# A change to a kernel

A Trainium2 kernel in raw Bass. Each change is traced through the code before it is run; then its result is given, and at the end why.

## The inputs

From the reference program:

~~~python
D_MODEL = 1024
BATCH = 1
SEQ = 128
DEPTH = 1
DEC_BATCH = 1
DEC_SEQ = 1024
PAST_LEN = 128
GRID_W = 64
D_MIX = D_MODEL
D_HY = D_MIX // 2
D_ML = D_MIX - D_HY
ML_HEADS = 4
ML_HD = D_ML // ML_HEADS
CHUNK = 128
HY_BANDS = 16
HY_EMB = 2 * HY_BANDS + 1
HY_FFN = 64
HY_DECAY_TARGET = 1e-2
HY_FAST_DECAY_PCT = 0.3
HY_SLOW_DECAY_PCT = 1.5
HY_MIN_DECAY = math.log(HY_DECAY_TARGET) / HY_SLOW_DECAY_PCT
HY_MAX_DECAY = math.log(HY_DECAY_TARGET) / HY_FAST_DECAY_PCT
D_FF = 2816
N_GATES = 4 * ML_HEADS
N_IN = 3 * D_HY + 4 * D_ML + N_GATES
N_MOD = 6 * D_MODEL
EPS = 1e-6
F32 = jnp.float32
kernel_name = 'hyena_mlstm_prefix_diffusion_step'
~~~

The reference program's inputs, by name, type and shape:

~~~text
x_prompt: float32 [1, 128, 1024]
x_sample: float32 [1, 1024, 1024]
state_mlstm_C: float32 [1, 1, 2, 4, 128, 128]
state_mlstm_n: float32 [1, 1, 2, 4, 128]
state_mlstm_m: float32 [1, 1, 2, 4]
c: float32 [1, 1024]
c_ctx: float32 [1024]
ada_w: float32 [1, 1024, 6144]
ada_b: float32 [1, 6144]
norm_mix_w: float32 [1, 1024]
w_in: float32 [1, 1024, 3600]
b_gate: float32 [1, 16]
hy_conv_w: float32 [1, 3, 1536]
hy_conv_b: float32 [1, 1536]
hy_filt_w1: float32 [1, 33, 64]
hy_filt_b1: float32 [1, 64]
hy_filt_w2: float32 [1, 64, 64]
hy_filt_b2: float32 [1, 64]
hy_filt_w3: float32 [1, 64, 64]
hy_filt_b3: float32 [1, 64]
hy_filt_w4: float32 [1, 64, 1024]
hy_freq: float32 [1, 64]
hy_bias: float32 [1, 512]
ml_conv_w: float32 [1, 3, 1024]
ml_conv_b: float32 [1, 1024]
ml_norm_w: float32 [1, 512]
w_out: float32 [1, 1024, 1024]
norm_ffn_w: float32 [1, 1024]
ffn_w_up: float32 [1, 1024, 5632]
ffn_conv_w: float32 [1, 3, 3, 5632]
ffn_conv_b: float32 [1, 5632]
ffn_w_down: float32 [1, 2816, 1024]
final_norm_w: float32 [1024]
~~~

## The kernel

This version passes the check below. Parts that the changes do not touch are left out, as marked.

~~~python
import math
from contextlib import ExitStack
import numpy as np
import concourse.bass as bass
from concourse import mybir
F32 = mybir.dt.float32
F32R = mybir.dt.float32r
ALU = mybir.AluOpType
ACT = mybir.ActivationFunctionType
P = 128
D = 1024
KD = D // P
# ... lines 13 to 16 left out
DH = 512
CH = DH // P
HEADS, HD = 4, 128
DFF = 2816
JF = DFF // P
QOFF, KOFF, VOFF, OOFF, GOFF = 3 * DH, 4 * DH, 5 * DH, 6 * DH, 7 * DH
W_IN_UNITS = [DH, DH + 256, 2 * DH, 2 * DH + 256, 0, 256] + [QOFF + 256 * i for i in range(8)]
EPS = 1e-6
UNIT = 2048
NT = T // P
ROWS = 64
PA = {}
at = 0
for name, n in (("ada_b", 48), ("norm_mix_w", 8), ("norm_ffn_w", 8), ("final_norm_w", 8),
                ("hy_conv_b", 12), ("hy_bias", 4), ("ml_conv_b", 8), ("ml_norm_w", 4)):
    PA[name] = at
# ... lines 33 to 42 left out
    step = np.arange(n, dtype=np.float32) / np.float32(n - 1)
# ... lines 44 to 55 left out
def constants():
# ... lines 57 to 80 left out
    tt = np.arange(P)[:, None]
# ... lines 82 to 88 left out
    ident = np.eye(P)
# ... lines 90 to 102 left out
class Chain:
    def __init__(self, eng, sem):
        self.eng, self.sem, self.n = eng, sem, 0
    def do(self, ins):
        self.n += 1
        ins.then_inc(self.sem, 1)
        self.eng.wait_ge(self.sem, self.n)
class WeightRing:
    def __init__(self, nc, ph, mem, used_at, ahead=0, first=0):
        self.nc, self.mem, self.ahead, self.first = nc, mem, ahead, first
# ... lines 113 to 124 left out
    def load(self, sp, u, src, view=None):
# ... lines 126 to 129 left out
    def split_hi(self, act, u, n=UNIT):
# ... lines 131 to 133 left out
        self.nc.scalar.activation(self.hi(u)[:, 0:n], self.raw(u)[:, 0:n], ACT.Copy).then_inc(self.hi_done, 1)
# ... lines 135 to 141 left out
def load_w_in(sp, ring, io, u, at):
    c0 = W_IN_UNITS[u]
    ring.load(sp, at, io["w_in"][0, :, c0:c0 + 256].rearrange("(k p) c -> p k c", p=P), lambda r: cols(r, 256))
def load_forward(sp, ring, io, u, at=0):
# ... lines 146 to 151 left out
def load_w_out(sp, ring, io, u, at=0):
    ring.load(sp, at + u, io["w_out"][0, :, 256 * u:256 * u + 256].rearrange("(k p) c -> p k c", p=P), lambda r: cols(r, 256))
def cols(u, width):
    return u.rearrange("p (k c) -> p k c", c=width)
def product(nc, banks, w_hi, w_lo, x_hi, x_lo, chunks, first=True, last=True):
    ins = None
    for n, k in enumerate(chunks):
        wh, wl = w_hi(k), w_lo(k)
        begin, end = first and n == 0, last and n == len(chunks) - 1
        for i, out in enumerate(banks):
            ins = nc.tensor.matmul(out, wh, x_hi(k, i), start=begin, stop=False)
        for i, out in enumerate(banks):
            ins = nc.tensor.matmul(out, wh, x_lo(k, i), start=False, stop=False)
        for i, out in enumerate(banks):
            ins = nc.tensor.matmul(out, wl, x_hi(k, i), start=False, stop=end)
# ... lines 167 to 186 left out
    def sb(self, name, shape, dt=F32, side="left"):
        return self.ctx.enter_context(self.nc.sbuf_tensor(f"{self.name}_{name}", shape, dt, side=side))
    def sem(self, name):
        self.sems.append(self.sem_ctx.enter_context(self.nc.semaphore(f"{self.name}_{name}")))
        return self.sems[-1]
# ... lines 192 to 196 left out
        self.nc, self.io = nc, io
# ... lines 198 to 240 left out
FULL = 6
# ... lines 242 to 244 left out
def project_and_hyena(nc, io, mem, dram, x, h_hi, h_lo, stage, first_memory):
# ... lines 246 to 268 left out
    with Phase(nc, "proj") as ph:
        ps, par = mem["psum"], mem["par"]
# ... lines 271 to 321 left out
        NQ = QOFF // P
        units = W_IN_UNITS
        items = []
        for u, c0 in enumerate(units):
# ... lines 326 to 401 left out
        def constant_raw(h):
            if h == 0:
                return mem["w_raw"][:, 1, 0:4 * P]
            return mem["w_raw"][:, 1, UNIT // 2 * ((h - 1) % 2):UNIT // 2 * ((h - 1) % 2) + UNIT // 2]
        def constant_width(h):
            return 4 * P if h == 0 else UNIT // 2
        def constant_loads(h):
            return 1 if h == 0 else 2 + (h - 1) // 2
        INVERSE = ((1, 2 * P), (0, UNIT), (1, UNIT), (0, UNIT), (1, UNIT))
        blk = ph.block()
        @blk.sync
        def _(sp):
# ... lines 414 to 418 left out
            def store(n):
# ... lines 420 to 422 left out
                if k == "tokens":
                    sp.wait_ge(evac, count(n, "tokens", "gates"))
                    c0 = units[u]
                    name, off = ("v", c0 - VOFF) if c0 < OOFF else ("o", c0 - OOFF)
# ... lines 427 to 437 left out
                dst = dram[k][b % CH]
                sp.dma_start(dst[:, 0:LS], src[:, 0:LS]).then_inc(sem, 16)
                sp.dma_start(dst[:, LS:T], src[:, PROMPT]).then_inc(sem, 16)
            def load_spectrum(kt):
                if kt < 0:
                    sp.wait_ge(gated, CH)
# ... lines 444 to 462 left out
            def load_y(g):
# ... lines 464 to 470 left out
                p, c = (g - 1) // CH, (g - 1) % CH
# ... lines 472 to 486 left out
            for n in range(len(items)):
                u = items[n][2]
                if n == first_item(u):
                    if u + 2 < len(units):
                        weights_ready(sp, u + 1 if u else 0)
                        c0 = units[u + 2]
                        sp.dma_start(cols(raw(u + 2), 256), io["w_in"][0, :, c0:c0 + 256].rearrange("(k p) c -> p k c", p=P))\
# ... lines 494 to 542 left out
                if n == 31:
# ... lines 544 to 546 left out
                    for i in range(2):
                        sp.dma_start(cols(mem["w_raw"][:, i, :], 256), io["w_out"][0, :, 256 * i:256 * i + 256]
# ... lines 549 to 552 left out
            sp.wait_ge(y_out, 16 * CH)
# ... lines 554 to 593 left out
        def _(pe):
            def norm_chunk(n):
# ... lines 596 to 598 left out
                for i, t in enumerate(GROUPS[g]):
                    last = nc.tensor.transpose(ps[:, 6 + n % 2, i * P:(i + 1) * P], x[:, t, k * P:(k + 1) * P], mem["ident"][:])
# ... lines 601 to 606 left out
            def weights(n):
                u, c = items[n][2], P * (items[n][1] % 2)
                wh, wl = cols(mem["w_hi"][:, u % 2, :], 256), cols(mem["w_lo"][:, u % 2, :], 256)
# ... lines 610 to 624 left out
            def turn(c):
# ... lines 626 to 628 left out
                for j in range(8):
                    s0 = (j // 4) + 256 * (j % 4)
                    last = nc.tensor.transpose(ps[:, 6 + j // 4, (j % 4) * P:(j % 4 + 1) * P], hv_stage(c)[:, s0:s0 + 255:2],
                                               mem["ident"][:])
                last.then_inc(v_turned, 1)
            def turn_prompt(c):
                pe.wait_ge(v_lo_done, 2 * c + 1)
                nc.tensor.transpose(ps[:, 6, 0:P], hv_stage(c)[:, PROMPT], mem["ident"][:]).then_inc(v_turned, 1)
            def sums(h):
                pe.wait_ge(c_lo_done, h + 1)
                if h == 0:
                    pe.wait_ge(v_lo_done, 2 * CH)
# ... lines 641 to 648 left out
            def transform_back(g):
                pe.wait_ge(y_lo_done, g + 1)
                pe.wait_ge(i_lo_done, 1 if g == 0 else 3 if g <= CH else 5)
                if g == 0:
                    pe.wait_ge(read, 9)
                elif g >= 2:
                    if g - 2 <= CH:
                        pe.wait_ge(kept, g - 1)
                    else:
                        pe.wait_ge(finished, g - 2 - CH)
                if g == 0:
                    yh, yl = (a[:].rearrange("p (t c) -> p t c", c=DH) for a in (y_hi, y_lo))
                    for c in range(CH):
# ... lines 662 to 683 left out
            for n in range(2, len(items)):
# ... lines 685 to 697 left out
                wh, wl = cols(mem["w_hi"][:, u % 2, :], 256), cols(mem["w_lo"][:, u % 2, :], 256)
# ... lines 699 to 706 left out
        def taps_of(n):
            b = items[n][1]
            w, bias, width, j = ("hy_conv_w", "hy_conv_b", 12, b) if b < NQ else ("ml_conv_w", "ml_conv_b", 8, b - NQ)
            return [par[:, PA[w] + width * t + j:PA[w] + width * t + j + 1] for t in range(3)], par[:, PA[bias] + j:PA[bias] + j + 1]
        @blk.scalar
        def _(act):
            def split_unit_hi(u):
                if u >= 2:
                    act.wait_ge(loaded, 16 * (u - 1))
                nc.scalar.activation(mem["w_hi"][:, u % 2, :], raw(u), ACT.Copy).then_inc(w_hi_done, 1)
            for n in range(CHUNKS):
                g, k = n // KD, n % KD
                act.wait_ge(full_done, n + 1)
                nc.scalar.activation(columns(h_hi[:, k, :], g), chunk(n), ACT.Copy).then_inc(hi_done, 1)
# ... lines 721 to 723 left out
            nc.scalar.activation(gh[:], gw[:], ACT.Copy).then_inc(gw_hi, 1)
            act.wait_ge(turned, CHUNKS)
            def split_constants_hi(h):
# ... lines 727 to 730 left out
                nc.scalar.activation(c_hi[:, 0:n], constant_raw(h), ACT.Copy).then_inc(c_hi_done, 1)
            def split_inverse_hi(e):
# ... lines 733 to 736 left out
                elif e >= 2:
                    act.wait_ge(back, 1 if e == 2 else 1 + CH)
                slot, n = INVERSE[e]
                nc.scalar.activation(i_hi[:, slot, 0:n], mem["w_raw"][:, 1, 0:n], ACT.Copy).then_inc(i_hi_done, 1)
            def split_y_hi(g):
# ... lines 742 to 744 left out
                nc.scalar.activation(y_hi[:], y_raw[:], ACT.Copy).then_inc(y_hi_done, 1)
            def convolution(n, i):
                what, j = part_at(n, i)
                if what in ("turn", "turn_prompt"):
                    step = 2 * j + (what == "turn_prompt")
                    act.wait_ge(v_turned, step + 1)
                    cut = slice(j * P, (j + 1) * P)
                    if what == "turn":
                        src = ps[:, 6:8, :].rearrange("p b (t c) -> p (b t) c", c=P)
                        nc.scalar.activation(v_hi[:, 0:8, cut], src, ACT.Copy).then_inc(v_hi_done, 1)
                    else:
                        nc.scalar.activation(v_hi[:, 8, cut], ps[:, 6, 0:P], ACT.Copy).then_inc(v_hi_done, 1)
                        if j == CH - 1:
# ... lines 758 to 760 left out
                elif what == "sums":
# ... lines 762 to 766 left out
                    nc.scalar.activation(vs[:, 2 * (j % 2) + 1, :], ps[:, 7, :], ACT.Copy).then_inc(odd, 1)
                    if j < 7:
                        split_constants_hi(j + 2)
                elif what == "back":
                    act.wait_ge(back, j + 1)
                    if j == 0:
                        nc.scalar.activation(conv_p[:], ps[:, 6, :], ACT.Copy).then_inc(kept, 1)
                    elif j <= CH:
                        nc.scalar.activation(even[:, j - 1, :], ps[:, 6 + j % 2, :], ACT.Copy).then_inc(kept, 1)
                    if 1 <= j < 2 * CH:
                        split_y_hi(j + 1)
                    if j == CH:
# ... lines 779 to 790 left out
            for n in range(len(items)):
# ... lines 792 to 803 left out
                if k == "gates":
                    out = product_at(n)
                    nc.scalar.activation(mem["gates"][:, 0:LS], out[:, 0:LS], ACT.Identity, bias=gb[:, 0:1])
                    nc.scalar.activation(mem["gates"][:, LS:T], out[:, PROMPT], ACT.Identity, bias=gb[:, 0:1]).then_inc(evac, 1)
                elif k == "tokens":
                    wait_stage_free(act, n)
                    slot = ps[:, 3 * (n % 2):3 * (n % 2) + 3, 0:256]
                    nc.scalar.activation(stage_of(n)[:, 0:768].rearrange("p (t c) -> p t c", c=256), slot,
                                         ACT.Copy if units[u] < OOFF else ACT.Sigmoid).then_inc(evac, 1)
                else:
                    w, bias = taps_of(n)
                    if k != "x1":
                        wait_stage_free(act, n)
                    nc.scalar.activation(target(n), product_at(n), ACT.Identity, scale=w[1], bias=bias).then_inc(center_done, 1)
# ... lines 818 to 824 left out
            nc.scalar.activation(mem["w_hi"][:, 0, :], mem["w_raw"][:, 0, :], ACT.Copy).then_inc(w_out_hi, 1)
        @blk.vector
        def _(dve):
# ... lines 828 to 834 left out
            for n in range(CHUNKS):
# ... lines 836 to 841 left out
                for a, z, j in parts:
                    ins = nc.vector.tensor_scalar(full[:, n % FULL, a:z], ps[:, 6 + n % 2, a:z], mem["gain_mix"][:, k, j:j + 1],
                                                  mem["mod"][:, k, j:j + 1], ALU.mult, ALU.add)
                ins.then_inc(full_done, 1)
# ... lines 846 to 914 left out
            def finish(c):
                gain, gain_p = mem["filter_gain"][:, c:c + 1], mem["filter_gain"][:, CH + c:CH + c + 1]
                dve.wait_ge(v_in, 32 * (c + 1))
                step.do(nc.vector.tensor_scalar_mul(value[:], value[:], par[:, PA["hy_bias"] + c:PA["hy_bias"] + c + 1]))
                dve.wait_ge(kept, 1 + CH)
# ... lines 920 to 922 left out
                dve.wait_ge(back, 2 + CH + c)
                step.do(stt(out=value[:, 1:LS:2], in0=ps[:, 6 + (1 + CH + c) % 2, :], scalar=gain, in1=value[:, 1:LS:2],
                            op0=ALU.mult, op1=ALU.add))
                tt(x0[:], value[:], x0[:], ALU.mult).then_inc(finished, 1)
            def convolution(n, i):
                what, j = part_at(n, i)
                if what in ("turn", "turn_prompt"):
                    dve.wait_ge(v_hi_done, 2 * j + 1 + (what == "turn_prompt"))
                    cut = slice(j * P, (j + 1) * P)
# ... lines 932 to 943 left out
                elif what == "back":
                    if 1 <= j < 2 * CH:
                        split_y_lo(j + 1)
                    if j == CH:
                        split_inverse_lo(3)
                    if j > CH:
                        finish(j - 1 - CH)
# ... lines 951 to 961 left out
            for n in range(len(items)):
# ... lines 963 to 977 left out
                if k == "hv":
                    dve.wait_ge(conved, c)
                    tt(out, out, x1[:, items[n][1] - 2 * CH, :], ALU.mult).then_inc(gated, 1)
                convolution(n, 2)
TWO_PI_PARTS = (6.28125, 0.0019350051879882812, 3.019916050561733e-07)
ROUND = 12582912.0
# ... lines 984 to 997 stand in the diff
        vec = mem["par"][:, PA["filter_vec"]:PA["filter_vec"] + 4]
        h = ph.sb("h", [P, FW])
# ... lines 1000 to 1008 left out
        absum = ph.sb("absum", [P, 2, DH])
        norm = ph.sb("norm", [P, 2 * CH])
# ... lines 1011 to 1018 left out
        ada_in = [ph.sem(f"ada_in{i}") for i in range(RING)]
        forward_in = [ph.sem(f"forward_in{i}") for i in range(2)]
        forward_hi = ph.sem("forward_hi")
        forward_lo = ph.sem("forward_lo")
        par_t = ph.sem("params_transposed")
# ... lines 1024 to 1030 stand in the diff
        sin_done = ph.sem("sin_done")
        w4_done = ph.sem("w4_sums_done")
        w4_split = ph.sem("w4_split")
        h_split = ph.sem("h_split")
# ... lines 1035 to 1039 left out
        sized = ph.sem("sizes_done")
        accumulated = ph.sem("sizes_accumulated")
        norm_mm = ph.sem("norm_product")
        step_sem = ph.sem("dve_step")
        ps, par = mem["psum"], mem["par"]
        ADA_BANK = 6
        row_place = {1: (4, 0), 0: (5, 0), 2: (5, 1), 3: (5, 2), 4: (5, 3), 5: (4, 1)}
        small = [(io["ada_b"].rearrange("l (b p) -> (l b) p", p=P), PA["ada_b"], 48)]
        for n in ("norm_mix_w", "norm_ffn_w", "hy_conv_b", "hy_bias", "ml_conv_b", "ml_norm_w"):
            small.append((io[n].rearrange("l (b p) -> (l b) p", p=P), PA[n], io[n].shape[1] // P))
        small.append((io["final_norm_w"].rearrange("(b p) -> b p", p=P), PA["final_norm_w"], 8))
        conv = [(io["hy_conv_w"].rearrange("l j (b p) -> (l j b) p", p=P), 0, 36),
# ... lines 1052 to 1054 left out
        ffn_bias = io["ffn_conv_b"].rearrange("l (b p) -> (l b) p", p=P)
        filt = [(io[n], 76 + i) for i, n in enumerate(("hy_filt_b1", "hy_filt_b2", "hy_filt_b3", "hy_freq"))]
        layer_w = [(io[f"hy_filt_w{i + 1}"][0], i, 33 if i == 0 else 64) for i in range(3)]
# ... lines 1058 to 1064 stand in the diff
            if j == NT - 1:
                return 0, slice(DH, FW)
            s0 = (j // 4) + 256 * (j % 4)
            half = s0 // DH
            return half, slice(s0 - DH * half, s0 - DH * half + 255, 2)
# ... lines 1070 to 1073 left out
        def _(sp):
            sp.dma_start(mem["ident"][:], io["k_ident"]).then_inc(ident_in, 16)
            sp.dma_start(h[:], io["k_z"]).then_inc(mlp_in, 16)
            sp.wait_ge(wide_zero, 1)
            for src, i, n in layer_w:
                for half in range(2):
                    at_ = 64 * half
                    sp.dma_start(wide[at_:at_ + n, i, at_:at_ + 64], src).then_inc(mlp_in, 16)
            loads = [(rows[r:r + n, 0, :], src) for src, r, n in small]
            for i in range(4):
                n = FROWS if i < 3 else 66
                loads.append((rows[0:n, 2 + i, :], ffn_taps[FROWS * i:FROWS * i + n, :]))
            loads.append((rows[66:110, 5, :], ffn_bias))
# ... lines 1087 to 1095 stand in the diff
                if p == 2:
                    sp.wait_ge(zeroed, 1)
                    for dst, src in loads:
                        sp.dma_start(dst, src).then_inc(rows_in, 16)
            sp.dma_start(forward_raw(0), io["k_prompt"]).then_inc(forward_in[0], 16)
            sp.dma_start(forward_raw(1), io["k_fwd"][0]).then_inc(forward_in[1], 16)
        @blk.gpsimd
        def _(pool):
            nc.gpsimd.memset(wide[:], 0.0).then_inc(wide_zero, 1)
            nc.gpsimd.memset(rows[:], 0.0).then_inc(zeroed, 1)
            pool.wait_ge(w4_in, 32)
            a, b = w4[:, 0:DH], w4[:, DH:2 * DH]
            nc.gpsimd.tensor_tensor(w4_pm[:, 0, :], a, b, ALU.add).then_inc(w4_done, 1)
            nc.gpsimd.tensor_tensor(w4_pm[:, 1, :], a, b, ALU.subtract).then_inc(w4_done, 1)
            pool.wait_ge(w4_split, 1)
            nc.gpsimd.tensor_tensor(w4_lo, w4_pm[:], w4_hi.bitcast(F32), ALU.subtract).then_inc(w4_split, 1)
# ... lines 1112 to 1121 left out
        def _(pe):
# ... lines 1123 to 1125 left out
                        pe.wait_ge(sin_done, 2 * layer - 1 + i)
                    nc.tensor.matmul(ps[:, i, 0:PIECE], wide[:, layer, :], h[:, i * PIECE:(i + 1) * PIECE],
                                     start=True, stop=True).then_inc(mm, 1)
# ... lines 1129 to 1151 stand in the diff
            pe.wait_ge(zeroed, 1)
            turn_rows(1)
            pe.wait_ge(mlp_in, 16 * n_mlp)
# ... lines 1155 to 1167 left out
            for j in range(NT):
                if j >= 2:
                    pe.wait_ge(tapped, 2 * (j - 1))
                half, at_ = positions_of(j)
# ... lines 1172 to 1183 stand in the diff
                    last = nc.tensor.matmul(ps[:, 4, CH * j + c:CH * j + c + 1], absum[:, j, c * P:(c + 1) * P],
                                            mem["ones"][:, 0:1], start=True, stop=True)
            last.then_inc(norm_mm, 1)
        @blk.scalar
        def _(act):
            act.wait_ge(zeroed, 1)
            first = [(rows[r:r + n, 1, :], src) for src, r, n in conv]
            first += [(rows[r:r + 1, 1, at_:at_ + 64], src) for src, r in filt for at_ in (0, 64)]
# ... lines 1192 to 1194 left out
                act.dma_start(decay[:, j, :], io["k_decay"][j]).then_inc(decay_in[j], 16)
            act.wait_ge(par_c, 1)
# ... lines 1197 to 1207 stand in the diff
                    act.wait_ge(arg_done, 2 * layer + i + 1)
                    nc.scalar.activation(h[:, at_], arg[:, at_], ACT.Sin).then_inc(sin_done, 1)
                if layer == 1:
                    act.wait_ge(w4_done, 2)
                    nc.scalar.activation(w4_hi, w4_pm[:], ACT.Copy).then_inc(w4_split, 1)
# ... lines 1213 to 1219 stand in the diff
                if j >= 2:
                    act.wait_ge(accumulated, j - 1)
# ... lines 1222 to 1229 stand in the diff
                nc.scalar.activation(mem["w_hi"][:, u, 0:n], forward_raw(u), ACT.Copy).then_inc(forward_hi, 1)
        def mlp_argument(dve, step, layer):
# ... lines 1232 to 1241 left out
        def _(dve):
# ... lines 1243 to 1245 left out
            nc.vector.tensor_copy(par[:, 128:256], ps[:, 4, 0:P]).then_inc(par_c, 1)
# ... lines 1247 to 1250 left out
            nc.vector.tensor_copy(par[:, 0:P], ps[:, 5, 0:P]).then_inc(par_c, 1)
            fp = par[:, 256:256 + 4 * FROWS].rearrange("p (i r) -> p i r", r=FROWS)
# ... lines 1253 to 1257 left out
            def accumulate(j):
                first, second = size[:, j % 2, 0, :], size[:, j % 2, 1, :]
                dve.wait_ge(sized, j + 1)
                if j in (0, 8):
                    tt(absum[:, j // 8], first, second, ALU.max).then_inc(accumulated, 1)
                else:
                    step.do(tt(largest[:], first, second, ALU.max))
                    dve.wait_ge(accumulated, j)
                    tt(absum[:, 0], absum[:, 0], largest[:], ALU.add).then_inc(accumulated, 1)
            for j in range(NT):
                i, bank = j % 2, 2 * (j % 2)
                dve.wait_ge(product_done, j + 1)
                dve.wait_ge(decay_in[i], 16 * (j // 2 + 1))
                if j >= 2:
                    dve.wait_ge(k_lo_done, j - 1)
                    dve.wait_ge(sized, j - 1)
# ... lines 1274 to 1281 left out
                    nc.vector.tensor_copy(second, first).then_inc(edge, 1)
                    dve.wait_ge(edge, 2 * (j // 8) + 2)
                if j:
                    accumulate(j - 1)
            accumulate(NT - 1)
# ... lines 1287 to 1293 stand in the diff
            for dst, w, blk_at in (("gain_mix", "norm_mix_w", 8), ("gain_ffn", "norm_ffn_w", 32)):
                for j in range(2):
                    step.do(nc.vector.scalar_tensor_tensor(
                        out=mem[dst][:, :, j], in0=mod[:, blk_at:blk_at + 8, j], scalar=1.0,
                        in1=par[:, PA[w]:PA[w] + 8], op0=ALU.add, op1=ALU.mult))
            dve.wait_ge(forward_lo, 2)
def transform_products(nc, pe, mem, ring, x_hi, x_lo, two, full, prompt_read, row_done, banks_read):
    ps = mem["psum"]
# ... lines 1302 to 1327 left out
def filter_spectra(nc, io, mem, dram, x_hi, x_lo, norm):
    with Phase(nc, "kt") as ph:
# ... lines 1330 to 1337 left out
        norm.semaphores(ph)
# ... lines 1339 to 1341 left out
        ps = mem["psum"]
        blk = ph.block()
        @blk.sync
        def _(sp):
            for u in range(2, 5):
                load_forward(sp, ring, io, u)
                norm.load(sp, u - 2)
# ... lines 1349 to 1370 left out
        def _(act):
            for kt in range(4):
# ... lines 1373 to 1378 left out
                nc.scalar.activation(spec[:, kt % 2, 1:4:2, :], ps[:, b + 1:b + 4:2, :], ACT.Copy).then_inc(odd, 1)
                if kt >= 2:
                    norm.take_root(act, kt - 2)
                if kt >= 1:
                    norm.squares(act, kt - 1)
            norm.take_root(act, 2)
        @blk.vector
        def _(dve):
# ... lines 1387 to 1390 left out
            for kt in range(4):
# ... lines 1392 to 1397 left out
                if kt >= 2:
                    norm.scale(dve, kt - 2)
                if kt >= 1:
                    norm.mean(dve, kt - 1)
            norm.scale(dve, 2)
def combine(nc, ps, b, spec, done):
    tt = nc.vector.tensor_tensor
# ... lines 1405 to 1409 left out
G_SRC, G_INTER, G_FLOOR, G_STATE = range(4)
def gate_rows(nc, io, mem, dram, col, wcb, mrow, q, k, kn, v, work, C):
    ps = mem["psum"]
    gates = mem["gates"]
    with Phase(nc, "rows") as ph:
# ... lines 1415 to 1479 left out
        def _(act):
            step = Chain(act, act_step)
            step.do(nc.scalar.activation(f, gates[ROWS:P, :], ACT.Copy))
# ... lines 1483 to 1487 left out
            for c in range(NT + 3):
# ... lines 1489 to 1496 left out
                nc.scalar.activation(dst, src, ACT.Copy).then_inc(copied, 1)
            nc.scalar.activation(mem["w_hi"][:, 1, :], mem["w_raw"][:, 1, :], ACT.Copy).then_inc(w_out_hi, 1)
# ... lines 1499 to 1507 left out
        def _(dve):
# ... lines 1509 to 1520 left out
            F_, B_ = slice(0, 32), slice(32, 64)
# ... lines 1522 to 1526 left out
            for rows, init in ((slice(0, LS), True), (slice(LS, T), False)):
# ... lines 1528 to 1541 left out
            def spread(a):
                return a.unsqueeze(2).broadcast_to([ROWS, NT, P])
# ... lines 1544 to 1550 left out
            for i in range(5):
                dve.wait_ge(tr, i + 1)
                c0, n = 2 * i, min(4, 18 - 4 * i)
                step.do(nc.vector.tensor_copy(col[:, c0:c0 + n // 2, :, :].rearrange("p c g r -> p (c g r)"), ps[:, i, 0:n * P]))
# ... lines 1555 to 1557 left out
        def _(pe):
            pe.wait_ge(k_in, 16)
            for c in range(NT + 3):
# ... lines 1561 to 1564 left out
                if c == NT + 2:
                    nc.tensor.transpose(ps[:, 6 + c % 2, 0:8], n_rows[:], mem["ident"][0:8, 0:8]).then_inc(turned, 1)
                    continue
                for h in range(HEADS):
                    src = k[:, h, c * P:(c + 1) * P] if c < NT else c_rows[:, 4 * (c - NT) + h, :]
                    ins = nc.tensor.transpose(ps[:, 6 + c % 2, h * P:(h + 1) * P], src, mem["ident"][:])
                ins.then_inc(turned, 1)
            pe.wait_ge(act_step, 9)
            for c in range(NT):
                for j, r in enumerate((r1, r2)):
                    n = 2 * c + j
                    ins = nc.tensor.transpose(ps[:, n // 4, (n % 4) * P:(n % 4 + 1) * P], r[:, c * P:(c + 1) * P], mem["ident"][:])
                    if n % 4 == 3 or n == 17:
                        ins.then_inc(tr, 1)
            for r in range(8):
                ins = nc.tensor.matmul(ps[:, 5, r * NT:(r + 1) * NT], sel[:, r, :], wc[:], start=True, stop=True)
            ins.then_inc(tr, 1)
# ... lines 1582 to 1586 left out
def phase_mlstm(nc, io, mem, dram):
    HC = HEADS
    with Phase(nc, "mlstm") as outer:
# ... lines 1590 to 1592 left out
        mem.update(mask=outer.sb("mask", [P, 2, P]))
# ... lines 1594 to 1598 left out
        C = outer.sb("C", [P, 2, 8, HD + 1])
# ... lines 1600 to 1603 left out
def chunk_scan(nc, mem, dram, q, k, kn, v, hacc, C, col, wcb, sum_sq):
    ps = mem["psum"]
# ... lines 1606 to 1615 left out
        last = [i for i in ups if i < n and units[i][0] == d and units[i][2] == s]
        return updates_before(last[-1]) + 1 if last else 0
    with Phase(nc, "scan") as ph:
# ... lines 1619 to 1640 left out
        B_S, B_N, B_C = 0, 2, 6
# ... lines 1642 to 1647 left out
        def _(sp):
            for n in range(N):
# ... lines 1650 to 1653 left out
                for i in range(2):
                    src = dram["scan_rows"][i:i + 1, HC * d:HC * d + HC, c * P:(c + 1) * P]
                    sp.dma_start(spread[:, n % RB, i], src.broadcast_to([P, HC, P])).then_inc(rows_in[n % RB], 16)
        @blk.tensor
        def _(pe):
            def scores(n):
                d, c, s, up = units[n]
                tok = slice(c * P, (c + 1) * P)
                if n >= 2:
                    pe.wait_ge(prob_done, n - 1)
                for h in range(HC):
                    ins = nc.tensor.matmul(heads(B_S + n % 2)[:, h, :], k[:, h, tok], q[:, h, tok], start=True, stop=True)
                ins.then_inc(score, 1)
            scores(0)
            for n in range(N):
# ... lines 1669 to 1678 left out
                for h in range(HC):
                    nc.tensor.matmul(wide(num, h), prob[:, n % 2, h, :], v[:, c, h, :], start=True, stop=False)
                    ins = nc.tensor.matmul(wide(num, h), qw[:, n % 2, h, :], C[:, s, 4 * d + h, :], start=False, stop=True)
                ins.then_inc(num_done, 1)
                if up:
# ... lines 1684 to 1687 left out
                    for h in range(HC):
                        ins = nc.tensor.matmul(wide(B_C, h), kn[:, c, h, :], wv[:, j % 2, h, :], start=True, stop=True)
                    ins.then_inc(state_mm, 1)
        @blk.gpsimd
        def _(pool):
            def masked(n):
# ... lines 1694 to 1697 left out
                nc.gpsimd.tensor_tensor(top[:, n % 2], spread[:, n % RB, 0],
                                        mem["mask"][:, d, :].unsqueeze(1).broadcast_to([P, HC, P]), ALU.add).then_inc(top_done, 1)
# ... lines 1700 to 1702 left out
            for n in range(N):
# ... lines 1704 to 1710 left out
                if up:
# ... lines 1712 to 1714 left out
                    w = col[:, c, G_STATE, 32 * d:32 * d + HC].unsqueeze(2).broadcast_to([P, HC, E])
                    nc.gpsimd.tensor_tensor(wv[:, j % 2], v[:, c], w, ALU.mult).then_inc(wv_done, 1)
        @blk.scalar
        def _(act):
# ... lines 1719 to 1727 left out
            for n in range(N):
# ... lines 1729 to 1732 left out
                for h in range(HC):
                    r = 32 * d + h
                    ins = nc.scalar.activation(dec[:, n % 2, h, :], top[:, n % 2, h, :], ACT.Exp, scale=-1.0,
                                               bias=col[:, c, G_SRC, r:r + 1])
                ins.then_inc(dec_done, 1)
# ... lines 1738 to 1742 left out
        def _(dve):
# ... lines 1744 to 1753 left out
            for n in range(N):
                d, c, s, up = units[n]
                rows = slice(32 * d, 32 * d + HC)
# ... lines 1757 to 1759 left out
                if up:
                    j, r0 = updates_before(n), 4 * d
                    dve.wait_ge(state_mm, j + 1)
                    for h in range(HC):
                        ins = stt(out=C[:, s, r0 + h, :], in0=C[:, s, r0 + h, :], scalar=wcb[:, r0 + h, c:c + 1],
                                  in1=wide(B_C, h), op0=ALU.mult, op1=ALU.add)
                    ins.then_inc(state_done, 1)
# ... lines 1767 to 1773 left out
                for h in range(HC):
                    ins = stt(out=hacc[:, c, h, :], in0=wide(num, h)[:, 0:HD], scalar=dn[:, h:h + 1], in1=hacc[:, c, h, :],
                              op0=ALU.mult, op1=ALU.add)
                ins.then_inc(out_done, 1)
                dve.wait_ge(out_done, n + 1)
def mlstm_output(nc, io, mem, dram, hacc, C, stage, ss):
    ps = mem["psum"]
    HC = HEADS
    with Phase(nc, "mout") as ph:
# ... lines 1783 to 1797 left out
        def _(sp):
# ... lines 1799 to 1804 left out
            for t in range(0, NT, 3):
                sp.wait_ge(cp, t + 3)
                at_ = slice(t * P, (t + 3) * P)
                sp.dma_start(dram["y"].rearrange("k p t -> p k t")[:, CH:KD, at_], stage[:, :, at_]).then_inc(stored, 16)
            sp.wait_ge(stored, 80)
        @blk.tensor
        def _(pe):
            for i in range(2):
                for h in range(HC):
                    ins = nc.tensor.transpose(ps[:, 4 + i, h * P:(h + 1) * P], C[:, 0, 4 * i + h, 0:HD], mem["ident"][:])
            nc.tensor.transpose(ps[0:8, 6, 0:P], C[:, 0, :, HD], mem["ident"][:]).then_inc(c_tr, 1)
            for t in range(NT):
# ... lines 1817 to 1819 left out
                for h in range(HC):
                    ins = nc.tensor.transpose(ps[:, t % 4, h * P:(h + 1) * P], hacc[:, t, h, :], mem["ident"][:])
                ins.then_inc(tr, 1)
        @blk.scalar
        def _(act):
            act.wait_ge(c_tr, 1)
            for i in range(2):
                nc.scalar.activation(c_out[:, 4 * i:4 * i + 4, :].rearrange("p h d -> p (h d)"), ps[:, 4 + i, :], ACT.Copy)\
                  .then_inc(c_cp, 1)
            nc.scalar.activation(n_out[:], ps[0:8, 6, 0:P], ACT.Copy).then_inc(c_cp, 1)
            act.wait_ge(mean, 1)
            nc.scalar.activation(ss[:], ss[:], ACT.Sqrt).then_inc(root, 1)
            w0 = PA["ml_norm_w"]
            for t in range(NT):
                act.wait_ge(tr, t + 1)
                for h in range(HC):
                    ins = nc.scalar.activation(stage[:, h, t * P:(t + 1) * P], ps[:, t % 4, h * P:(h + 1) * P], ACT.Copy,
                                               scale=mem["par"][:, w0 + h:w0 + h + 1])
                ins.then_inc(cp, 1)
        @blk.vector
        def _(dve):
# ... lines 1841 to 1845 left out
            for t in range(NT):
                step.do(tt(hacc[:, t], hacc[:, t], ss[:, t, :].unsqueeze(2).broadcast_to([P, HC, HD]), ALU.mult))
                dve.wait_ge(o_in[t // 3], 16)
                tt(hacc[:, t], hacc[:, t], o[:, t], ALU.mult).then_inc(gated, 1)
GRID_W = 64
GRID_H = LS // GRID_W
# ... lines 1852 to 1875 left out
def ffn_norm(nc, mem, x, mean_sq, h_hi, h_lo):
    AFFINE_ON_DVE, LO_ON_DVE = (1, 5, 7), (2, 6)
    ps = mem["psum"]
    with Phase(nc, "norm2") as ph:
# ... lines 1880 to 1901 left out
        def affine(eng, k):
            if k >= 3:
                wait_lo(eng, k - 3)
            for j, (a, b) in enumerate(((0, LS), (LS, T))):
                src, dst = normed[:, k % 2, a:b], full[:, k % 3, a:b]
                gain, shift = mem["gain_ffn"][:, k, j:j + 1], mem["mod"][:, 24 + k, j:j + 1]
                if maker(k) == "act":
                    ins = nc.scalar.activation(dst, src, ACT.Identity, scale=gain, bias=shift)
                else:
                    ins = nc.vector.tensor_scalar(dst, src, gain, shift, ALU.mult, ALU.add)
            ins.then_inc(full_by[maker(k)], 1)
# ... lines 1913 to 1924 left out
        def _(act):
            nc.scalar.activation(root[:], mean_sq[:], ACT.Sqrt).then_inc(root_done, 1)
            for k in range(KD):
# ... lines 1928 to 1931 left out
                nc.scalar.activation(h_hi[:, k, :], full[:, k % 3, :], ACT.Copy).then_inc(hi_done, 1)
# ... lines 1933 to 1938 left out
        def _(dve):
# ... lines 1940 to 1942 left out
            for t in range(NT):
                nc.vector.tensor_scalar_mul(diag[:, t, :], mem["ident"][:], rstd[:, t:t + 1]).then_inc(diag_done, 1)
# ... lines 1945 to 1956 left out
def output_projection(nc, io, mem, dram, x, mean_sq):
    ps = mem["psum"]
    with Phase(nc, "oproj") as ph:
# ... lines 1960 to 1974 left out
        sums = ph.sem("token_sums")
# ... lines 1976 to 1993 left out
        def _(act):
            for k in range(KD):
                act.wait_ge(y_in[k % 4], 16 * (k // 4 + 1))
                nc.scalar.activation(y_hi[:, k, :], y[:, k % 4, :], ACT.Copy).then_inc(hi, 1)
            for n in range(2 * NT):
                t, half = n // 2, n % 2
                act.wait_ge(x_turned, n + 1)
                nc.scalar.activation(x[:, 4 * half:4 * half + 4, t * P:(t + 1) * P],
                                     ps[:, 6 + half, :].rearrange("p (k t) -> p k t", t=P), ACT.Copy).then_inc(x_done, 1)
# ... lines 2003 to 2024 left out
        def _(dve):
# ... lines 2026 to 2029 left out
            for n in range(KD):
                dve.wait_ge(full, n + 1)
                add_gated(nc, slot_banks(ps, n), x[:, n, :], mem["mod"][:, 16 + n, :]).then_inc(added, 1)
# ... lines 2033 to 2072 left out
def feed_forward(nc, io, mem, x, h_hi, h_lo):
    ps, par = mem["psum"], mem["par"]
# ... lines 2075 to 2081 left out
    with Phase(nc, "mlp") as ph:
# ... lines 2083 to 2121 left out
        def load(sp, u):
# ... lines 2123 to 2129 left out
            else:
                c0 = 256 * i + (DFF if kind == "v" else 0)
# ... lines 2132 to 2136 left out
        def split_hi(act, u):
# ... lines 2138 to 2142 left out
            nc.scalar.activation(w_hi[:, u % 2, :], w_raw, ACT.Copy).then_inc(w_hi_done, 1)
# ... lines 2144 to 2155 left out
        def weight(i, loc, t):
            at_ = PA["ffn_conv_w"] + 2 * JF * t + block_of(i, loc)
            return par[:, at_:at_ + 1]
        def bias(i, loc):
            at_ = PA["ffn_conv_b"] + block_of(i, loc)
# ... lines 2161 to 2188 left out
        def _(act):
# ... lines 2190 to 2205 left out
            def gated_hi(i, j):
# ... lines 2207 to 2211 left out
                nc.scalar.activation(gated_pair(i, j)[0], acc_a[:, j, :], ACT.Copy).then_inc(g_hi_done, 1)
# ... lines 2213 to 2234 left out
        def _(dve):
            stt = nc.vector.scalar_tensor_tensor
            steps = [0]
            def tap(i, loc, acc, t, before):
# ... lines 2239 to 2241 left out
                r0, r1, c0, c1 = max(0, -dy), GRID_H - max(0, dy), max(0, -dx), GRID_W - max(0, dx)
# ... lines 2243 to 2247 left out
                ins = stt(out=out, in0=image(up_at)[:, r0 + dy:r1 + dy, c0 + dx:c1 + dx], scalar=weight(i, loc, t), in1=out,
                          op0=ALU.mult, op1=ALU.add)
                if t == TAPS - 1:
                    ins.then_inc(conv_done, 1)
                    return None
                ins.then_inc(tap_done, 1)
# ... lines 2254 to 2263 left out
            def down_add(m):
# ... lines 2265 to 2268 left out
                for a, z, j in parts:
                    out = x[:, cb, BW * b + a:BW * b + z]
                    ins = stt(out=out, in0=src[:, a:z], scalar=gate[:, j:j + 1], in1=out, op0=ALU.mult, op1=ALU.add)
                ins.then_inc(added, 1)
# ... lines 2273 to 2343 left out
def final_norm(nc, io, mem, x):
    ps = mem["psum"]
    with Phase(nc, "final") as ph:
# ... lines 2347 to 2368 left out
        def _(sp):
            sp.dma_start(w[:], io["final_norm_w"].rearrange("(o c) -> o c", o=1).broadcast_to([P, D])).then_inc(w_in, 16)
# ... lines 2371 to 2413 left out
def build(nc, io):
    with ExitStack() as ctx:
        def sb(name, shape, dt=F32):
            return ctx.enter_context(nc.sbuf_tensor(name, shape, dt))
        mem = {"psum": ctx.enter_context(nc.psum_tensor("psum", [P, 8, 512], F32)),
               "par": sb("par", [P, NPAR]), "mod": sb("mod", [P, 48, 2]),
               "gain_mix": sb("gain_mix", [P, KD, 2]), "gain_ffn": sb("gain_ffn", [P, KD, 2]),
               "ident": sb("ident", [P, P]), "ones": sb("ones", [P, P]),
               "filter_gain": sb("filter_gain", [P, 2 * CH]),
               "w_raw": sb("w_raw", [P, 2, UNIT]), "w_hi": sb("w_hi", [P, 2, UNIT], F32R),
# ... lines 2424 to 2433 left out
        with Phase(nc, "front") as front:
            with Phase(nc, "head") as head:
# ... lines 2436 to 2441 left out
                with Phase(nc, "rownorm") as ph:
                    norm = RowNorm(nc, io, ph)
# ... lines 2444 to 2456 left out
    io = {n: nc.dram_tensor(n, a.shape, F32, kind="ExternalInput").ap() for n, a in arrays.items()}
    for n, shape in OUTS:
        io[n] = nc.dram_tensor(n, shape, F32, kind="ExternalOutput").ap()
# ... lines 2460 to 2462 left out
~~~

## The check

Each version is built for the chip and then run in the instruction-level simulator with its race detector on. The run must end, and the outputs must be finite and agree with the reference within bounds. A version can fail by a data race, a semaphore race, a deadlock, NaN or inf, wrong values, a read of memory that it has not written, or a refusal by the build. The simulator fills memory that was never written with NaN and refuses most reads of bytes that still belong to an earlier tile.

## Change 1, to the kernel above

~~~diff
--- before.py
+++ after.py
@@ -984,14 +984,14 @@
 FW = DH + LP
 def modulation_and_taps(nc, io, mem, k_hi, k_lo):
     PARTS, AW, RING = 24, 512, 3
-    HK = KD // 2
+    SIDES = 4
     BLOCKS = 6 * KD
     PIECE = FW // 2
     with Phase(nc, "filt") as ph:
         rows = ph.sb("rows", [P, 6, P])
         cond = ph.sb("cond", [P, KD, 2])
         ada = ph.sb("ada", [P, RING, UNIT])
-        part_rows = ph.sb("part_rows", [2, 2, AW])
+        part_rows = ph.sb("part_rows", [P, 2, AW])
         wide = ph.sb("layer_w", [P, 3, P])
         w4 = ph.sb("w4", [P, 2 * DH])
         w4_pm = ph.sb("w4_pm", [P, 2, DH])
@@ -1024,7 +1024,7 @@
         par_c = ph.sem("params_copied")
         cond_ready = ph.sem("conditions_ready")
         part_done = ph.sem("part_done")
-        part_copied = ph.sem("part_copied")
+        group_copied = ph.sem("group_copied")
         mod_turned = ph.sem("mod_transposed")
         mm = ph.sem("mlp_product")
         arg_done = ph.sem("arg_done")
@@ -1058,7 +1058,7 @@
         n_rows = len(small) + 5
         n_rows1 = len(conv) + 2 * len(filt)
         n_mlp = 1 + 2 * len(layer_w)
-        sizes = [1, 2, 2] + [2] * (NT - 1) + [3]
+        sizes = [1, 2, 2] + [1] * (NT - 1) + [11]
         part_at = [range(sum(sizes[:i]), sum(sizes[:i + 1])) for i in range(len(sizes))]
         assert sum(sizes) == PARTS
         def positions_of(j):
@@ -1087,9 +1087,8 @@
             for p in range(PARTS):
                 if p >= RING:
                     sp.wait_ge(part_done, p - RING + 1)
-                r0, c0 = HK * P * (p % 2), AW * (p // 2)
-                sp.dma_start(cols(ada[:, p % RING, :], AW), io["ada_w"][0, r0:r0 + HK * P, c0:c0 + AW]
-                             .rearrange("(k p) c -> p k c", p=P)).then_inc(ada_in[p % RING], 16)
+                r0, c0 = P * (p % KD), UNIT * (p // KD)
+                sp.dma_start(ada[:, p % RING, :], io["ada_w"][0, r0:r0 + P, c0:c0 + UNIT]).then_inc(ada_in[p % RING], 16)
                 if p == 0:
                     for half in range(2):
                         sp.dma_start(w4[64 * half:64 * half + 64, :], io["hy_filt_w4"][0]).then_inc(w4_in, 16)
@@ -1129,23 +1128,26 @@
             def turn_rows(i):
                 bank, at_ = row_place[i]
                 nc.tensor.transpose(ps[:, bank, at_ * P:(at_ + 1) * P], rows[:, i, :], mem["ident"][:]).then_inc(par_t, 1)
-            def turn_part(q):
-                pe.wait_ge(part_copied, q + 1)
-                if q == 0:
+            def turn_group(g):
+                pe.wait_ge(group_copied, SIDES * (g + 1))
+                if g == 0:
                     pe.wait_ge(par_c, 4)
-                for b in range(4):
-                    last = nc.tensor.transpose(ps[:, 5, 8 * q + 2 * b:8 * q + 2 * b + 2], part_rows[:, q % 2, b * P:(b + 1) * P],
-                                               mem["ident"][0:2, 0:2])
+                for side in range(SIDES):
+                    on = slice(32 * side, 32 * side + 2)
+                    for b in range(4):
+                        at_ = 2 * (16 * g + 4 * side + b)
+                        last = nc.tensor.transpose(ps[:, 5, at_:at_ + 2], part_rows[on, g % 2, b * P:(b + 1) * P],
+                                                   mem["ident"][on, on])
                 last.then_inc(mod_turned, 1)
             def ada_parts(group):
                 for p in part_at[group]:
+                    g, k = p // KD, p % KD
                     pe.wait_ge(ada_in[p % RING], 16 * (p // RING + 1))
-                    q = p // 2
-                    if p % 2 == 0 and q >= 2:
-                        pe.wait_ge(part_copied, q - 1)
-                    for k in range(HK * (p % 2), HK * (p % 2) + HK):
-                        last = nc.tensor.matmul(ps[0:2, ADA_BANK + q % 2, :], cond[:, k, :], cols(ada[:, p % RING, :], AW)[:, k % HK, :],
-                                                start=(k == 0), stop=(k == KD - 1))
+                    if k == 0 and g >= 2:
+                        pe.wait_ge(group_copied, SIDES * (g - 1))
+                    for side in range(SIDES):
+                        last = nc.tensor.matmul(ps[32 * side:32 * side + 2, ADA_BANK + g % 2, :], cond[:, k, :],
+                                                ada[:, p % RING, side * AW:(side + 1) * AW], start=(k == 0), stop=(k == KD - 1))
                     last.then_inc(part_done, 1)
             pe.wait_ge(ident_in, 16)
             pe.wait_ge(rows1_in, 16 * n_rows1)
@@ -1172,12 +1174,13 @@
                 on = slice(64 * half, 64 * half + 64)
                 product(nc, [ps[:, 2 * (j % 2) + i, :] for i in range(2)], lambda k: h_hi[on, at_], lambda k: h_lo[on, at_],
                         lambda k, i: w4_hi[on, i, :], lambda k, i: w4_lo[on, i, :], range(1)).then_inc(product_done, 1)
+                if j == 6:
+                    turn_group(0)
                 if j >= 1:
-                    turn_part(j - 1)
                     ada_parts(2 + j)
             ada_parts(2 + NT)
-            for q in range(NT - 1, PARTS // 2):
-                turn_part(q)
+            for g in range(1, PARTS // KD):
+                turn_group(g)
             pe.wait_ge(accumulated, NT)
             for j in range(2):
                 for c in range(CH):
@@ -1197,11 +1200,13 @@
             c0 = PA["cond"]
             nc.scalar.activation(cond[:], par[:, c0:c0 + 16].rearrange("p (j k) -> p k j", j=2), ACT.Silu)\
               .then_inc(cond_ready, 1)
-            def copy_part(q):
-                act.wait_ge(part_done, 2 * q + 2)
-                if q >= 2:
-                    act.wait_ge(mod_turned, q - 1)
-                nc.scalar.activation(part_rows[:, q % 2, :], ps[0:2, ADA_BANK + q % 2, :], ACT.Copy).then_inc(part_copied, 1)
+            def copy_group(g):
+                act.wait_ge(part_done, KD * (g + 1))
+                if g >= 2:
+                    act.wait_ge(mod_turned, g - 1)
+                for side in range(SIDES):
+                    on = slice(32 * side, 32 * side + 2)
+                    nc.scalar.activation(part_rows[on, g % 2, :], ps[on, ADA_BANK + g % 2, :], ACT.Copy).then_inc(group_copied, 1)
             for layer in range(3):
                 for i in range(2):
                     at_ = slice(i * PIECE, (i + 1) * PIECE)
@@ -1213,7 +1218,8 @@
             act.wait_ge(sin_done, 6)
             nc.scalar.activation(h_hi[:], h[:], ACT.Copy).then_inc(h_split, 1)
             for j in range(NT):
-                copy_part(j)
+                if j == 5:
+                    copy_group(0)
                 act.wait_ge(tapped, 2 * j + 2)
                 act.wait_ge(edge, 2 * (1 + j // 8))
                 nc.scalar.activation(k_hi[:, :, j, :], summed[:, j % 2], ACT.Copy).then_inc(k_hi_done, 1)
@@ -1222,8 +1228,8 @@
                 nc.scalar.activation(size[:, j % 2], summed[:, j % 2], ACT.Abs).then_inc(sized, 1)
                 if j + 2 < NT:
                     act.dma_start(decay[:, j % 2, :], io["k_decay"][j + 2]).then_inc(decay_in[j % 2], 16)
-            for q in range(NT, PARTS // 2):
-                copy_part(q)
+            for g in range(1, PARTS // KD):
+                copy_group(g)
             for u in range(2):
                 act.wait_ge(forward_in[u], 16)
                 n = forward_width(u)
@@ -1287,7 +1293,7 @@
             dve.wait_ge(norm_mm, 1)
             step.do(nc.vector.tensor_copy(norm[:], ps[:, 4, 0:2 * CH]))
             step.do(nc.vector.reciprocal(mem["filter_gain"][:], norm[:]))
-            dve.wait_ge(mod_turned, PARTS // 2)
+            dve.wait_ge(mod_turned, PARTS // KD)
             mod = mem["mod"]
             step.do(tt(mod[:], ps[:, 5, 0:2 * BLOCKS].rearrange("p (b j) -> p b j", j=2),
                        par[:, PA["ada_b"]:PA["ada_b"] + BLOCKS].unsqueeze(2).broadcast_to([P, BLOCKS, 2]), ALU.add))
~~~

### Trace

1. The hunks in order.
- `HK` goes, `SIDES = 4` comes.
- `part_rows` grows from [2, 2, 512] to [128, 2, 512].
- `part_copied` becomes `group_copied`.
- `sizes` becomes [1,2,2] + [1]*(NT-1) + [11].
- The `ada` load takes rows `P*(p % KD)` and columns `UNIT*(p // KD)` into slot p % 3.
- `turn_group(g)` issues 16 transposes into bank 5, reading partitions 32*side..+2.
- `ada_parts` issues four matmuls per part into `ps[32*side:32*side+2, 6 + g % 2, :]`.
- PE calls `turn_group(0)` at j == 6 and groups 1 and 2 after the loop.
- ACT `copy_group(g)` makes four copies, group 0 at j == 5 and groups 1 and 2 after the loop.
- The DVE wait becomes `mod_turned >= 3`.

2. Counts. The old sizes sum to 5 + 2(NT-1) + 3 = 24, so NT = 9. The new sum is 5 + 8 + 11 = 24 and the assert holds. `part_at`: {0}, {1,2}, {3,4}; list index 2+j holds part 4+j for j = 1..8 (parts 5..12); index 11 holds 13..23. Accumulation groups: g = 0 is p 0..7, g = 1 is p 8..15, g = 2 is p 16..23. The calls for indices 0..2 sit in lines 1155 to 1167, left out.

3. Load and values. p = 0: rows 0:128, columns 0:2048, slot 0. p = 9: rows 128:256, columns 2048:4096, slot 0. p = 23: rows 896:1024, columns 4096:6144, slot 2, ending exactly at N_MOD = 6144. Slot reuse waits `part_done >= p-2`, raised by the last matmul of part p-3. The Trainium skill, "TensorE: Matmul & The Clock Gate", states that matmuls start and end in program order, so that increment covers all four. Side s of group g holds weight columns 2048g + 512s, and block b lands at `2*(16g + 4s + b)`, which is block index (2048g + 512s + 128b)/128. The last write is 94:96, matching `2 * BLOCKS` = 96. The mapping is right.

4. Do four open groups in one bank clear each other's bits? All four sides use `start=(k == 0)` in bank 6. The Trainium skill, "PSUM — Partial Sum Buffer", states that a first matmul clears bits over the bank only on the quadrants it writes, and that groups in different quadrants of one bank are independent. Outputs start at 0, 32, 64 and 96 with M = 2, one quadrant each, full 512 columns. K is 128 from partition 0, so these are column tiles of one row tile. No other printed PE write of this phase targets bank 6 or 7 (`row_place` uses 4 and 5, `product` 0..3). Accumulation is sound.

5. Bank 6/7 ordering. `copy_group(0)` waits `part_done >= 8` (p = 7, issued at PE j = 3) and reads bank 6 while PE writes group 1 into bank 7. Group 2 starts at p = 16 in bank 6 behind `group_copied >= 4`, all four copies of group 0. `copy_group(1)` waits 16 and reads bank 7; PE by then writes bank 6 only. `copy_group(2)` waits 24. No engine pair shares a bank.

6. `part_rows`. ACT writes partitions 32s..32s+2 of slot g % 2, and the transposes read exactly those rows behind `group_copied >= 4(g+1)`. Unwritten partitions are never read. `copy_group(2)` rewrites slot 0 behind `mod_turned >= 1`, the end of `turn_group(0)`. Bytes per partition stay 2*512*4 = 4096, so there is no growth. `mem["ident"][on, on]` is a 2×2 identity starting on the same partition as the data, loaded behind `ident_in`.

7. Deadlock? PE at j = 6 first waits `tapped >= 10`, issues the product, then waits `group_copied >= 4`. ACT reaches j = 5 after iteration 4, which needs `tapped >= 10` (DVE j = 4, needing product 4) and `accumulated >= 3` (DVE's `accumulate(2)` in j = 3). All precede PE j = 6. After the loop PE waits 4 at p = 16 (already met), then 8 and 12. ACT finishes j = 8 with `tapped >= 18` and `accumulated >= 7`, both depending on products already issued. `copy_group(2)` needs part 23, issued before `turn_group(1)`, and `mod_turned >= 1`. `mod_turned` ends at 3 and `group_copied` at 12. No cycle forms.

8. Semaphore races? `group_copied` is raised by ACT alone, a strict FIFO queue, and the waits are 4, 4, 8 and 12. `part_done` and `mod_turned` come from PE alone. Each `ada_in` slot has one DMA in flight, as p+3 is issued only after part p was consumed. Each wait has a single meaning.

9. Bank 5 against DVE. The earlier reads of bank 5 raise `par_c`, and `turn_group(0)` keeps `pe.wait_ge(par_c, 4)`. The DVE read of `ps[:, 5, 0:96]` waits for 3. Both ends are ordered.

10. The transposes in `turn_group`. Before, every transpose read `part_rows[:, ...]` and `ident[0:2, 0:2]` from partition 0, one row tile. Now side 0 reads partitions 0:2, side 1 32:34, side 2 64:66 and side 3 96:98. The tensor page cited in step 3 says the row position of the tile follows the operands' SBUF start partition, and that matmuls in distinct row groups run concurrently, starting a few nanoseconds apart. All 16 write `ps[:, 5, ...]`: all 128 partitions, so all four quadrants of bank 5. For g = 0, side 0 b = 3 writes columns 6:8 from row tile 0, and the next instruction, side 1 b = 0, writes 8:10 from row tile 32. Is anything between them? The only waits stand before the loop, and the only increment follows the last transpose. The PSUM page cited in step 4 states that different row tiles may not access one bank at once, that software must synchronise them, and that such writes into one bank and quadrant collide even on few columns, silently corrupting at one or two columns. Disjoint columns do not help, and queue order only fixes start and end order, not overlap. This is raw Bass, so no wait is added. The conflict stands at three side boundaries in every group, first in `turn_group(0)` at j = 6.

11. Operand legality. Starts of 0/32/64/96 are the listed tile positions, for PSUM outputs and SBUF operands alike. The ACT copies keep input and output on the same partitions, fp32. The tensor page has a remark on a quadrant 3 fault in the bus table, yet it also reports 4× row and 4×4 tilings measured. The printed rules do not show a refusal, though the start at 96 leaves a smaller risk at build time.

12. Weighing. Indices, accumulation, slot reuse and semaphore counts all close. The unsynchronised row-tile writes into bank 5 are issued back to back on every schedule. A build refusal over partition 96 would come earlier but is only possible. The forecast is a PSUM bank conflict reported as a data race in `turn_group(0)`.

Verdict before the run: it fails with a data race (chance of passing: 30 in 100).

### Result

The version failed with a data race.

~~~text
PsumBankConflict: PSUM bank conflict (core 0): PE WRITE(psum) and the earlier PE WRITE(psum) both use PSUM bank 5, partitions 0-31, and nothing orders them: the earlier instruction is PE instruction #98 and engine PE is only synchronized with PE instructions through #74. PSUM collision: two Tensor Engine matmuls from different row tiles (stationary operands at SBUF partitions 0 and 32, tiling mode 32x128) write the same PSUM bank quadrant (partitions 0-127 and 0-127) without ordering. The PE array runs different row tiles of one tiling mode concurrently; on trn2 this is NRT error 1004 (PSUM_COLLISION) at 4 or more fp32 columns per matmul and silently wrong sums at 1-2 columns.
Prior Instruction I-300 :  PE Matmult out=[dt.float32@psum_set+2566:[[4096, 128], [1, 2]]] in=[dt.float32@ident_set:[[128, 2], [1, 2]], dt.float32@filt_part_rows_set+384:[[1024, 2], [1, 128]]] start_tensor_calc=True stop_tensor_calc=True is_transpose=True tile_size=(32, 128) tile_position=(0, 0) 
Current Instruction I-301 :  PE Matmult out=[dt.float32@psum_set+2568:[[4096, 128], [1, 2]]] in=[dt.float32@ident_set+4128:[[128, 2], [1, 2]], dt.float32@filt_part_rows_set+32768:[[1024, 2], [1, 128]]] start_tensor_calc=True stop_tensor_calc=True is_transpose=True tile_size=(32, 128) tile_position=(32, 0) 
~~~

## Trying a fix

Step 10 already found this fault. I-300 is side 0's last transpose, columns 6:8 of bank 5, from row tile 0; I-301 is side 1's first, columns 8:10, from row tile 32. This repair puts a completion wait at each side boundary, between groups too.

~~~diff
--- before.py
+++ after.py
@@ -1135,9 +1135,11 @@
                 for side in range(SIDES):
                     on = slice(32 * side, 32 * side + 2)
+                    if g or side:
+                        pe.wait_ge(mod_turned, SIDES * g + side)
                     for b in range(4):
                         at_ = 2 * (16 * g + 4 * side + b)
                         last = nc.tensor.transpose(ps[:, 5, at_:at_ + 2], part_rows[on, g % 2, b * P:(b + 1) * P],
                                                    mem["ident"][on, on])
-                last.then_inc(mod_turned, 1)
+                    last.then_inc(mod_turned, 1)
             def ada_parts(group):
                 for p in part_at[group]:
@@ -1204,5 +1206,5 @@
                 act.wait_ge(part_done, KD * (g + 1))
                 if g >= 2:
-                    act.wait_ge(mod_turned, g - 1)
+                    act.wait_ge(mod_turned, SIDES * (g - 1))
                 for side in range(SIDES):
                     on = slice(32 * side, 32 * side + 2)
@@ -1294,5 +1296,5 @@
             step.do(nc.vector.tensor_copy(norm[:], ps[:, 4, 0:2 * CH]))
             step.do(nc.vector.reciprocal(mem["filter_gain"][:], norm[:]))
-            dve.wait_ge(mod_turned, PARTS // KD)
+            dve.wait_ge(mod_turned, SIDES * (PARTS // KD))
             mod = mem["mod"]
             step.do(tt(mod[:], ps[:, 5, 0:2 * BLOCKS].rearrange("p (b j) -> p b j", j=2),
~~~

Each side now ends with an increment that PE awaits before changing row tile, so no two row tiles are in flight in bank 5. The count ends at 12: ACT waits for 4 before reusing slot 0, DVE for 12. PE waits only on transposes it has already issued, so no cycle forms, and its increments are ordered. The remaining risk is a fault that the first stop hid, such as one in the later groups; it looks small. Chance of passing: 90 in 100.

The patched version passed the check.

The run confirms that the waits on `mod_turned` end the reported conflict and that counts 4 and 12 for ACT and DVE let the run finish with right values; the patched version was not run on a chip. This cures the fault: every change of row tile in `turn_group` now follows a wait for the side before. The wait added before group 1 repeats an order that was already there. It gives up the overlap between sides; the grouped loads and four-sided matmuls stay.

## Why change 1 failed

The rule comes from the Trainium skill, "PSUM — Partial Sum Buffer": different row tiles must not write one bank at the same time, and software must order them. In the original kernel all the transposes of `turn_part` started at partition 0, one row tile, so queue order was enough.

A chip would likely be harmed too: the page reports silently wrong results at one or two columns, and these writes have two (not run).

The trace in hindsight. Step 10 decided it and named the reported pair exactly. It counted the three side boundaries within a group but not the one from side 3 of group 1 to side 0 of group 2, which the patched version also orders; `turn_group(1)` and `turn_group(2)` follow each other after the loop, and `copy_group(2)` does not wait for `turn_group(1)`. From group 0 to group 1 change 1 had an order: `turn_group(1)` waits for copies that wait for part 15, whose matmuls PE issues after `turn_group(0)`. The doubt in steps 11 and 12 is settled for the build: operands and outputs starting at partition 96 were accepted, since the run reached the simulator; the chip is not run. Step 2 marked its left-out calls. Step 7 relied on the left-out increments of `tapped`, and step 9 on partly left-out reads of bank 5 behind `par_c >= 4`, neither marked. The trace named no second fault, and the patched version showed none.

To carry over. When a change moves matmul or transpose operands to SBUF start partitions 32, 64 or 96, check whether TensorE instructions from different row tiles, with no wait for completion between them, write the same PSUM bank and quadrant. Within one tiling mode, disjoint columns and queue order do not protect them; one row tile, separate banks or a semaphore wait on the earlier write's completion does.
